# A change to a kernel

A Trainium2 kernel in raw Bass. Each change is traced through the code before it is run; then its result is given, and at the end why.

## The inputs

From the reference program:

~~~python
D_MODEL = 1024
BATCH = 1
SEQ = 512
DEPTH = 2
N_A_LAYERS = DEPTH // 2
N_B_LAYERS = DEPTH - N_A_LAYERS
D_SSM = D_MODEL
SSM_GROUP = 16
N_GROUPS = D_SSM // SSM_GROUP
STATE = 64
N_HEADS = 16
HEAD_DIM = 64
D_ATT = N_HEADS * HEAD_DIM
D_FF = 2816
CONV_W = 3
Q_BLOCK = 128
EPS = 1e-6
DT_MIN = 1e-3
DT_MAX = 1e-1
CTX_LEN = 256
GRID_W = 64
ROPE_BASE = 10000.0
GQA_HEADS = 8
GQA_KV_HEADS = 2
GQA_HEAD_DIM = 64
MLA_HEADS = 8
MLA_Q_RANK = 256
MLA_KV_RANK = 128
MLA_NOPE_DIM = 64
MLA_ROPE_DIM = 32
MLA_V_DIM = 64
ATTN_WIDTH = GQA_HEADS * GQA_HEAD_DIM + MLA_HEADS * MLA_V_DIM
ATTN_SPLITS = (GQA_HEADS * GQA_HEAD_DIM, GQA_KV_HEADS * GQA_HEAD_DIM, GQA_KV_HEADS * GQA_HEAD_DIM,
               MLA_Q_RANK, MLA_KV_RANK, MLA_ROPE_DIM, ATTN_WIDTH)
ATTN_IN = (GQA_HEADS + 2 * GQA_KV_HEADS) * GQA_HEAD_DIM + MLA_Q_RANK + MLA_KV_RANK + MLA_ROPE_DIM + ATTN_WIDTH
HY_WIDTH = D_MODEL
HY_ORDER = 2
HY_SHORT = 3
HY_BANDS = 16
HY_EMB = 1 + 2 * HY_BANDS
HY_FFN = 64
def setup_inputs(seed=0):
    out = dict(first_inputs(seed))
    for name, value in second_inputs(seed + 1).items():
        if name != "x":
            out[name + "_2"] = value
    return out
def setup_inputs(seed=0):
    import zlib
    import numpy as np
    out = dict(_drawn_inputs(seed))
    spreads = {}
    factors = {'norm_mix': 5.403,
     'norm_ffn': 2.794,
     'norm_kv': 5.363,
     'norm_final': 2.871,
     'ssm_a_re': 8.0,
     'ssm_b_re': 3.208,
     'ssm_b_im': 3.172,
     'ssm_c_re': 3.218,
     'ssm_c_im': 3.164,
     'ffn_conv_b': 8.0,
     'ctx_2': 3.129,
     'ada_b_2': 4.483,
     'norm_w_2': 4.952,
     'attn_q_norm_2': 8.0,
     'attn_k_norm_2': 8.0,
     'mla_q_norm_2': 8.0,
     'mla_kv_norm_2': 8.0,
     'hy_conv_b_2': 21.495,
     'hy_ffn_b1_2': 4.393,
     'hy_ffn_b2_2': 3.472,
     'hy_freq_2': 8.0}
    for name, (base, spread) in spreads.items():
        noise = np.random.default_rng([zlib.crc32(name.encode()), seed]).standard_normal(out[name].shape)
        drawn = base * np.exp(spread * noise) if base else spread * noise
        out[name] = __import__('jax').numpy.asarray(drawn.astype(out[name].dtype))
    for name, factor in factors.items():
        out[name] = (out[name] * factor).astype(out[name].dtype)
    return out
~~~

## The kernel

This version passes the check below. Parts that the changes do not touch are left out, as marked.

~~~python
from contextlib import ExitStack
import numpy as np
import concourse.bass as bass
from concourse import mybir
ALU = mybir.AluOpType
ACT = mybir.ActivationFunctionType
AX = mybir.AxisListType
F32 = mybir.dt.float32
F32R = mybir.dt.float32r
P = 128
D = 1024
KT = D // P
L = 512
LC = 256
LA = LC + L
F = 2816
FT = F // P
G, GS, ST = 64, 16, 64
GH = G // 2
# ... lines 20 to 46 left out
def build(nc, A, out):
    ctx = ExitStack()
    with ctx:
# ... lines 50 to 56 left out
        sq = sb("sq", 4 * L)
        rms = sb("rms", L)
# ... lines 59 to 62 left out
        with nc.sbuf_tensor("Hb", [P, KT * L], F32) as Hb, nc.sbuf_tensor("ring", [P, SLOTS * PANEL], F32) as ring, \
                nc.sbuf_tensor("big", [P, BIG], F32) as big:
# ... lines 65 to 78 left out
        def mat(n):
            return mats[:, MATS[n] * P:(MATS[n] + 1) * P]
# ... lines 81 to 86 left out
        S = {n: sem(n) for n in (
            "consts_in", "x_in0", "x_in1", "x_in2", "x_in3", "ssm_in", "sq_ready", "sq_used", "h_ready", "x_ready",
            "dve_step", "act_step", "pool_step", "ssm_par_act", "ba_ready", "pw_ready", "hid_one", "d_in", "ada_in0",
            "ada_in1", "w_hi", "w_lo", "w_read", "h_raw", "yt_hi", "h_hi", "h_lo", "gate_hi", "ada_step",
            "ada_sums", "masks_ready", "ca_ready", "bbz_ready", "x_states", "k_diag", "t_zero", "t_in0", "t_in_pool0", "t_in1", "t_in_pool1", "t_in2", "t_in_pool2", "t_in3", "t_in_pool3",
            "conv_base", "silu_ready", "ln_ready", "sp_raw", "cum_done", "s_lat",
# ... lines 93 to 106 left out
        def take(pe, key, bank=None, n=1, release=None):
            if bank is None:
                bank = turn[0] % 8
                turn[0] += 1
            for r in {last_release[b] for b in range(bank, bank + n)} - {None}:
                pe.wait_ge(*r)
            filled[bank] += 1
            if release is None:
                freed[bank] += 1
                release = (bank_free[bank], freed[bank])
            for b in range(bank, bank + n):
                last_release[b] = release
            assert key not in tile, key
            tile[key] = (bank, filled[bank], release)
            return psum[:, bank:bank + n, :] if n > 1 else psum[:, bank, :]
        def ps(key, n=1):
            b = tile[key][0]
            return psum[:, b:b + n, :] if n > 1 else psum[:, b, :]
        def full(key):
            return bank_full[tile[key][0]], tile[key][1]
        def free(key):
            return tile[key][2]
        def fills(ins, key):
            ins.then_inc(bank_full[tile[key][0]], 1)
# ... lines 131 to 177 left out
        def split_buf(name, k):
            return sq[:, (2 + k % 2) * L:(3 + k % 2) * L] if name == "nw1" else scr[:, (k % 4) * L:(k % 4 + 1) * L]
        NW1_ROWS = ((0, 1, 2), (3, 4, 5), (6, 7))
        SPLIT_AT = {n: KT * i for i, n in enumerate(("ffn0", "kv", "mix1", "ffn1", "nw1"))}
# ... lines 182 to 191 left out
        def bigv(at, w):
            return big[:, at:at + w]
        P1, P2, XS, CAO = 0, 8192, 16384, 20544
        BA = bigv(P1, 8192).rearrange("p (r g m) -> p r g m", r=2, g=GH)
        T = bigv(P1, 8192).rearrange("p (f q j g h) -> p f q j g h", f=2, q=2, j=CH, g=GH // 2)
        BT = bigv(P2, 8192).rearrange("p (r g m) -> p r g m", r=2, g=GH)
        KA = bigv(P2 + 4096, 4096).rearrange("p (q j g h) -> p q j g h", q=2, j=CH, g=GH // 2)
# ... lines 199 to 206 stand in the diff
        U = Hb[:, :].rearrange("p (g c) -> p g c", g=G)
        XST = bigv(XS, 65 * 64).rearrange("p (c r g) -> p c r g", c=65, r=2)
        CAR = bigv(CAO, 4608).rearrange("p (g j h) -> p g j h", g=GH, j=9)
        CAI = bigv(CAO + 4608, 4608).rearrange("p (g j h) -> p g j h", g=GH, j=9)
        BB = sq[:, 0:1024].rearrange("p (r g h) -> p r g h", r=2, g=GH)
        PW = sq[:, 1024:1600].rearrange("p (r j g) -> p r j g", r=2, j=9)
        RTMP = sq[:, 1600:1728].rearrange("p (a r g) -> p a r g", a=2, r=2)
        A8 = sq[:, 1728:1856].rearrange("p (a r g) -> p a r g", a=2, r=2)
        CC = scr[:, 0:1024].rearrange("p (r g h) -> p r g h", r=2, g=GH)
# ... lines 216 to 221 stand in the diff
        SM = small[:, :].rearrange("p (a g) -> p a g", g=32)
        HHI, HLO = (h[:, :].rearrange("p (k t) -> p k t", k=KT) for h in (h_hi, h_lo))
        FHI = f_hi[:, :].rearrange("p (k t) -> p k t", k=FT)
        FLO_T = f_lo[:, :].rearrange("p (k t) -> p k t", k=FT)
        LATE_HI, LATE_LO = (f_lo[:, at:at + KT * L].rearrange("p (k t) -> p k t", k=KT) for at in (3072, 3072 + KT * L))
        H_PARTS = {"ffn0": (LATE_HI, LATE_LO), "kv": (LATE_HI, LATE_LO), "mix1": (HHI, HLO), "ffn1": (HHI, HLO),
                   "nw1": (HHI, HLO), "wo2": (HHI, HLO),
# ... lines 229 to 237 left out
        R = rms[:, 0:L]
# ... lines 239 to 248 left out
        def ada_weights(j):
            v = (ffn_buf[:, 4 * L:4 * L + HALF], sq[:, 0:HALF])[j % 2] if ada_beside_up(j) else \
                ffn_buf[:, (j % 2) * HALF:(j % 2 + 1) * HALF]
            return v.rearrange("p (k n) -> p k n", k=KT)
        def ada_sums(j):
            v = sq[:, HALF:2 * HALF] if ada_beside_up(j) else ffn_buf[:, 2 * HALF:3 * HALF]
# ... lines 255 to 260 left out
        KQ = [v[:, 3 * L:4 * L] for v in (scr, sq)]
        def half(h):
            return slice(64 * (h % 2), 64 * (h % 2) + 64)
        ZW = 1280
        ZAT = (0, 512, 1024, 896)
        LN_ = [scr[:, 0:ZW], sq[:, 0:ZW]]
# ... lines 267 to 284 left out
        PR = [sq[:, 0:LA], sq[:, LA:2 * LA], bigv(4096 + 4 * LA, LA)]
# ... lines 286 to 296 left out
        KPE = Hb[:, 0:LA]
# ... lines 298 to 301 left out
        ZT = sq[:, :].rearrange("p (s n) -> p s n", s=4)
# ... lines 303 to 312 left out
        SILU_G = (rms[:, 0:L], sq[:, 0:L])
# ... lines 314 to 319 left out
        FSUM = [sq[:, 512 * i:512 * i + 512] for i in range(2)]
# ... lines 321 to 326 left out
        HID = (sq[:, 0:512], bigv(28672, 512))
# ... lines 328 to 384 left out
        def _(pe):
            n_sq = [0]
            nh = [0]
            def keep_clock(n, bank=None):
                b = turn[0] % 8 if bank is None else bank
                if n and last_release[b]:
                    pe.wait_ge(*last_release[b])
                for _ in range(n):
                    pe.matmul(psum[:, b, 0:256], mat("ident"), mats[:, 0:256], start=True, stop=True)
            def sum_product(o, w, v, first, last):
                for j in range(4):
                    i = pe.matmul(o[32 * j:32 * j + 32, 0:P], w, v[:, j * P:(j + 1) * P], start=first, stop=last,
                                  skip_group_check=True)
                return i
            def sums_before(name):
                o = take(pe, ("norm", name))
                pe.wait_ge(S["sq_sum"], sq_sums(name, KT - 2))
                ones = SUM_COLS[:, KT, :] if name == "nw0" else mat("ones")[:, 0:32]
# ... lines 403 to 405 left out
            def sums_last(name):
                pe.wait_ge(S["sq_ready"], SUMMED[name] + KT)
                n_sq[0] = SUMMED[name] + KT
                w = SUM_COLS[:, KT - 1, :] if name == "nw0" else mat("ones")[:, 0:32]
                fills(sum_product(ps(("norm", name)), w, sq_of(name, KT - 1), False, True), ("norm", name))
            def factor(name):
                def mid(t):
# ... lines 413 to 415 left out
                    if t == 1:
                        if name == "kv":
                            o = take(pe, ("rc", name))
                            pe.wait_ge(S["rn_ready"], WIDE_NORMS.index(name) + 1)
                            fills(pe.transpose(o[:, 0:P], rows_of(name), mat("ident")), ("rc", name))
                        spread(name)
                return mid
            def norm(name):
                src, n, m, _ = norm_src(name)
                o = take(pe, ("norm", name))
                for k in range(len(src)):
                    pe.wait_ge(S["sq_ready"], n_sq[0] + 1)
                    n_sq[0] += 1
                    if name in WIDE_NORMS:
                        for j in range(n // P):
                            i = pe.matmul(o[32 * j:32 * j + 32, 0:P], mat("ones")[:, 0:32],
                                          sq_of(name, k)[:, j * P:(j + 1) * P], start=k == 0, stop=k == len(src) - 1, skip_group_check=True)
                    else:
                        i = pe.matmul(o[:, 0:n], mat(m), sq[:, (k % 4) * L:(k % 4) * L + n], start=k == 0,
# ... lines 435 to 437 left out
                fills(i, ("norm", name))
                if name in WIDE_NORMS and name not in ("mix0", "ctx", "nw1"):
                    spread(name)
            def spread(name):
                key, r, n = ("rb", name), R_RELEASE.get(name), norm_src(name)[1]
                keep_clock(3 if name == "final2" else 0)
                o = take(pe, key, release=r and (S[r[0]], r[1]))
                pe.wait_ge(S["rn_ready"], WIDE_NORMS.index("nw0" if name == "final" else name) + 1)
                for j in range(n // P):
                    at = 32 * j + 16 * (name == "nw0")
                    pick = mat("ident")[0:n // 4, at:at + 1].broadcast_to([n // 4, P])
                    i = pe.matmul(o[:, j * P:(j + 1) * P], pick, rows_of(name), start=True, stop=True)
                fills(i, key)
            def x_release(base, m):
                return None if base is None else (S["x_ready"], base + m + 1)
            def lin(name, w, nb, src, kts=KT, wait=None, n=L, ms=2, x_base=None, beside=None):
                for p_ in range(nb):
                    s, wp = panel(pe, w[p_][:, :], kts)
                    for m in range(ms):
                        key = (name, ms * p_ + m)
                        o = take(pe, key, release=x_release(x_base, ms * p_ + m))
# ... lines 459 to 463 left out
                        fills(i, key)
# ... lines 465 to 469 left out
            for nb in range(4):
                s, wp = panel(pe, A["ssm_w_in"][nb][:, :], KT)
                for jt in range(2):
                    key = ("u", nb, jt)
                    o = take(pe, key, bank=(2 + 2 * nb + jt) % 4)
                    for jj in range(2):
                        for k in range(KT):
                            if nb == 0 and jt == 0 and jj == 0:
                                h_wait(k)
                            t0 = (2 * jt + jj) * P
                            i = pe.matmul(o[:, jj * 256:jj * 256 + 256], H[:, k, t0:t0 + P], wp[:, k, :],
                                          start=k == 0, stop=k == KT - 1)
                    fills(i, key)
                    if nb == 0 and jt == 0:
                        pe.wait_ge(S["consts_in"], 16)
                        norm("mix0")
                    if (nb, jt) == (1, 0):
                        o = take(pe, ("rb", "mix0"), bank=1)
                        pe.wait_ge(S["rn_ready"], 1)
# ... lines 489 to 508 stand in the diff
                o = take(pe, key)
                for i_ in range(4):
# ... lines 511 to 524 stand in the diff
                            c0 = (r * 4 + g_) * 64
                            i = pe.matmul(o[gh * 64:gh * 64 + 64, c0:c0 + 64],
                                          BT[:, r, 4 * t + g_, gh * 64:gh * 64 + 64],
                                          U[:, gh * GH + 4 * t + g_, :], start=True, stop=True)
                fills(i, key)
            for t in range(8):
                key = ("K", t)
                o = take(pe, key)
                if t == 0:
                    pe.wait_ge(S["ca_ready"], 1)
                    pe.wait_ge(S["bbz_ready"], 3)
                for g_ in range(4):
                    for r, ca in enumerate((CAR, CAI)):
                        i = pe.matmul(o[0:32, g_ * P:(g_ + 1) * P], BBZ[:, r, 4 * t + g_, :],
                                      ca[:, 4 * t + g_, 0:8, :].rearrange("p j h -> p (j h)"), start=r == 0, stop=r == 1)
                fills(i, key)
            tiles = [take(pe, ("Y", t)) for t in range(8)]
            for q in range(2):
                for gh in range(2):
                    pe.wait_ge(S[f"t_in{2 * q + gh}"], 64)
                    pe.wait_ge(S[f"t_in_pool{2 * q + gh}"], 64)
                    for t in range(4 * q, 4 * q + 4):
# ... lines 547 to 559 stand in the diff
                fills(i, ("Y", t))
            for m in range(8):
                key = ("YT", m)
                h0, ci = (m // 4) * 64, m % 4
                o = take(pe, key)
                if m == 0:
                    for t in range(8):
                        pe.wait_ge(*free(("Y", t)))
                for jo in range(CH):
                    i = pe.transpose(o[:, jo * 64:jo * 64 + 64], YTM[h0:h0 + 64, jo, ci * P:(ci + 1) * P],
                                     mat("ident")[h0:h0 + 64, h0:h0 + 64])
                fills(i, key)
            def lin_split(key_of, w, tiles, hi_wait, lo_wait, beside=None, x_base=None, h=(HHI, HLO), mid=None, row_last=False):
                h_of, l_of = [(lambda k, v=v: v[k] if isinstance(v, list) else v[:, k, :]) for v in h]
                for t in range(tiles):
                    key = key_of(t)
                    o = take(pe, key, release=x_release(x_base, t))
# ... lines 577 to 588 left out
                    fills(i, key)
# ... lines 590 to 602 left out
            def ada_turn(j):
                key = ("ada", j)
                o = take(pe, key)
                pe.wait_ge(S["ada_sums"], j + 1)
                for v in range(1 + (j < 24)):
                    i = pe.transpose(o[:, v * P:(v + 1) * P], ada_sums(j)[:, v, :], mat("ident"))
                fills(i, key)
            def ffn(l):
# ... lines 611 to 615 left out
                for m in range(KT):
                    key = (f"down{l}", m)
                    o = take(pe, key, release=x_release(8 + 16 * l, m))
                    for kc in range(3):
# ... lines 620 to 631 left out
                        else:
                            fills(i, key)
# ... lines 634 to 643 left out
            for c in range(2):
                tiles = [take(pe, ("v", c, t)) for t in range(4)]
                for q in range(4):
                    hi, lo = half_panel(pe, A["kv_v"][4 * c + q][:, :], KT)
                    hi, lo = (w.rearrange("p k n -> p (k n)").rearrange("p (k n) -> p k n", k=2) for w in (hi, lo))
                    for t in range(4):
                        for k in range(2):
                            kk, tok = 2 * q + k, slice(t * P, (t + 1) * P)
# ... lines 652 to 654 left out
                        if q == 3:
                            fills(i, ("v", c, t))
# ... lines 657 to 911 left out
            def filter_norm(u):
# ... lines 913 to 917 left out
                fills(i, key)
            def filters(u):
                for d, t in FILTERS:
                    key = ("f", u, d, t)
                    o = take(pe, key)
# ... lines 923 to 926 left out
                    fills(i, key)
# ... lines 928 to 933 left out
            for u in range(4):
                if u < 3:
                    filters(u + 1)
                for f in range(2):
                    for a, (tab, par) in enumerate(((FWDC, 0), (FWDC, 1), (FWDS, 0), (FWDS, 1))):
                        key = ("fs", u, f, a)
                        o = take(pe, key)
# ... lines 941 to 945 left out
                        fills(i, key)
                if u < 3:
                    filter_norm(u)
            def z_turn(o_, hf):
                for t in range(4):
                    key = ("zt", o_, hf, t)
                    o = take(pe, key)
                    for c in range(4):
                        k = 4 * hf + c
# ... lines 955 to 957 left out
                        i = pe.transpose(o[:, c * P:(c + 1) * P], Z0[:, k, p0:p0 + 255:2], mat("ident"))
                    fills(i, key)
            def z_spectrum(o_, hf, f):
                u = 4 * o_ + 2 * hf + f
                for a, (tab, par) in enumerate(((FWDC, 0), (FWDC, 1), (FWDS, 0), (FWDS, 1))):
                    key = ("sp", u, a)
                    o = take(pe, key)
                    for t in range(2):
                        if f == 0 and a in (0, 1):
                            pe.wait_ge(*free(("zt", o_, hf, 2 * par + t)))
                        i = pe.matmul(o, tab[:, 2 * par + t, f * P:(f + 1) * P],
                                      ZT[:, 2 * par + t, :], start=t == 0, stop=t == 1)
                    fills(i, key)
            def z_back(o_, hf):
                keys = [("y", o_, 4 * hf + c) for c in range(4)]
                for f in range(2):
                    for c in range(4):
                        if f == 0:
                            take(pe, keys[c])
                        o = ps(keys[c])
                        if c == 0:
                            pe.wait_ge(S["yw"], 2 * (2 * o_ + hf) + f + 1)
                        for par in range(2):
                            for q, tab in enumerate((INVC, INVS)):
# ... lines 982 to 984 left out
                        if f:
                            fills(i, keys[c])
# ... lines 987 to 1011 left out
        def _(sp):
            def put(dst, src, s):
                sp.dma_start(dst, src).then_inc(S[s], 16)
            put(SM[:, 0:3, :], A["ssm_a"][:, :, :], "ssm_in")
            put(cols[:, :], A["cols"][:, :], "cols_in")
            for i in range(2):
                put(X[:, 2 * i:2 * i + 2, :], A["x"][:, 2 * i:2 * i + 2, :], f"x_in{i}")
            for n, (src, dst, landed, after) in enumerate(loads):
                if n == 1:
                    for i in range(2, 4):
                        put(X[:, 2 * i:2 * i + 2, :], A["x"][:, 2 * i:2 * i + 2, :], f"x_in{i}")
                    put(BRAW[:, :, :, :], A["ssm_b"][:, :, :, :], "bc_in")
# ... lines 1024 to 1030 stand in the diff
                            for j in range(0, CH, 2):
                                put(T[16 * j:16 * j + 16, hf, q, j:CH, :, :], KA[16 * hf:16 * hf + 16, q, 0:CH - j, :, :],
                                    f"t_in{2 * q + hf}")
                if n == spectra_at[0]:
                    for u in range(8):
                        sp.wait_ge(S["spec_used"], u + 1)
                        put(spec[u // 4, (u // 2) % 2, u % 2], SPO[:, :], "spec_out")
                for w in after:
                    sp.wait_ge(*w)
                sp.dma_start(dst, src).then_inc(landed, 16)
            for i in range(4):
                sp.wait_ge(S["out_done"], 2 * i + 2)
                put(out[:, 2 * i:2 * i + 2, :], X[:, 2 * i:2 * i + 2, :], "result_out")
            sp.wait_ge(S["result_out"], 64)
        @block.scalar
        def _(act):
            steps = [0]
            def step(i):
                i.then_inc(S["act_step"], 1)
                steps[0] += 1
            def own():
                act.wait_ge(S["act_step"], steps[0])
            n_used, n_x = [0], [0]
            def norm(name, ready=None, then=None, mid=None):
# ... lines 1055 to 1059 left out
                for k, s in enumerate(src):
# ... lines 1061 to 1064 left out
                    act.activation(sq[:, (k % 4) * L:(k % 4) * L + n], s, ACT.Square).then_inc(S["sq_ready"], 1)
# ... lines 1066 to 1074 left out
                else:
                    dst, o = rms[:, 0:n], ps(("norm", name))[:, 0:n]
# ... lines 1077 to 1082 left out
            def evac(key, dst, src=None, func=ACT.Copy, **kw):
                act.wait_ge(*full(key))
                frees(act.activation(dst, ps(key) if src is None else src, func, **kw), key)
# ... lines 1086 to 1136 left out
            act.wait_ge(S["dve_step"], 1)
# ... lines 1138 to 1142 left out
            for nb in range(4):
                for jt in range(2):
                    key = ("u", nb, jt)
                    act.wait_ge(*full(key))
                    if nb == 0 and jt == 0:
                        act.wait_ge(*free(("rb", "mix0")))
                    for jj in range(2):
                        v = ps(key)[:, jj * 256:jj * 256 + 256].rearrange("p (g h) -> p g h", g=16)
                        i = act.activation(UTM[:, 16 * nb:16 * nb + 16, 2 * jt + jj, :], v, ACT.Copy,
                                           scale=R4[:, 2 * jt + jj:2 * jt + jj + 1])
                        if jj:
                            frees(i, key)
# ... lines 1155 to 1165 stand in the diff
                if t == 0:
                    act.wait_ge(*full(("U", 7)))
                frees(act.activation(XST[:, 1:65, :, 4 * t:4 * t + 4].rearrange("p c r g -> p r g c"),
                                     ps(key).rearrange("p (r g c) -> p r g c", r=2, g=4), ACT.Copy), key)
            for t in range(8):
                evac(("K", t), KA[0:32, t // 4, :, 4 * (t % 4):4 * (t % 4) + 4, :].rearrange("p j g h -> p g j h"),
                     src=ps(("K", t))[0:32, :].rearrange("p (g j h) -> p g j h", g=4, j=CH))
# ... lines 1173 to 1184 left out
            for m in range(8):
# ... lines 1186 to 1190 left out
                evac(("glu", 2 * m + 1), scr[:, (m % 2) * L:(m % 2 + 1) * L], func=ACT.Sigmoid)
# ... lines 1192 to 1321 left out
            def small_squares(i):
# ... lines 1323 to 1327 left out
                for k, s in enumerate(src):
                    act.activation(sq[:, k * L:k * L + n], s, ACT.Square).then_inc(S["sq_ready"], 1)
# ... lines 1330 to 1426 left out
            def spectrum_odd(u, f):
                act.wait_ge(S["spec_used"], 2 * u + f)
                for a in (1, 3):
                    evac(("fs", u, f, a), scr[:, (a // 2) * 512:(a // 2) * 512 + 512])
# ... lines 1431 to 1448 left out
            def z_turn(o_, hf):
                if 2 * o_ + hf:
                    act.wait_ge(*full(("sp", 4 * o_ + 2 * hf - 1, 3)))
                for t in range(4):
                    evac(("zt", o_, hf, t), ZT[:, t, :])
            def z_odd(u):
                if u:
                    act.wait_ge(S["cs_ready"], 2 * u)
                    act.wait_ge(*free(("sp", u - 1, 0)))
                    act.wait_ge(*free(("sp", u - 1, 2)))
                for a, i in ((1, 0), (3, 1)):
                    evac(("sp", u, a), OCS[:, i, :])
            def z_skip(o_, hf):
                act.wait_ge(*full(("zt", o_, hf, 3)))
                for k in range(4 * hf, 4 * hf + 4):
# ... lines 1464 to 1468 left out
            for n in range(32):
# ... lines 1470 to 1476 left out
                else:
                    if t >= 2:
                        act.wait_ge(S["gate2"], t - 1)
                    if t == 1:
                        act.wait_ge(*full(("sp", 7, 3)))
                    if t:
                        z_hi(t - 1)
                    evac(("zg", t), SILU_G[t % 2], func=ACT.Silu)
# ... lines 1485 to 1500 left out
        def _(pool):
            steps = [0]
            def step(i):
                i.then_inc(S["pool_step"], 1)
                steps[0] += 1
            def own():
                pool.wait_ge(S["pool_step"], steps[0])
            pool.wait_ge(S["bc_in"], 32)
            pool.wait_ge(S["pw_ready"], 1)
            for j in range(9):
                wr, wi = (PW[:, r, j, :].rearrange("p (g a) -> p g a", a=1).broadcast_to([P, GH, GS]) for r in range(2))
                cr, ci = CC[:, 0, :, :], CC[:, 1, :, :]
                step(pool.tensor_tensor(CAR[:, :, j, :], cr, wr, ALU.mult))
                step(pool.tensor_tensor(CT[:, 0, :, :], ci, wi, ALU.mult))
                own()
                step(pool.tensor_tensor(CAR[:, :, j, :], CAR[:, :, j, :], CT[:, 0, :, :], ALU.subtract))
                step(pool.tensor_tensor(CAI[:, :, j, :], cr, wi, ALU.mult))
                own()
                step(pool.tensor_tensor(CT[:, 1, :, :], ci, wr, ALU.mult))
                own()
                step(pool.tensor_tensor(CAI[:, :, j, :], CAI[:, :, j, :], CT[:, 1, :, :], ALU.add))
            own()
            for hf in range(2):
# ... lines 1524 to 1530 stand in the diff
            own()
            dg = CT[0:32, 0, :, :]
            pool.tensor_tensor(dg, eye.rearrange("p (a h) -> p a h", a=1).broadcast_to([32, GH, GS]),
                               scr[0:32, 0:GH].rearrange("p (g a) -> p g a", a=1).broadcast_to([32, GH, GS]), ALU.mult) \
                .then_inc(S["k_diag"], 1)
            pool.wait_ge(S["k_diag"], 1)
            for q in range(2):
                for t in range(4 * q, 4 * q + 4):
# ... lines 1539 to 1542 left out
                for hf in range(2):
                    for j in range(1, CH, 2):
                        pool.dma_start(T[16 * j:16 * j + 16, hf, q, j:CH, :, :], KA[16 * hf:16 * hf + 16, q, 0:CH - j, :, :]) \
                            .then_inc(S[f"t_in_pool{2 * q + hf}"], 16)
# ... lines 1547 to 1616 left out
            for a in range(2):
                own_, other = slice(64 * a, 64 * a + 64), slice(64 - 64 * a, 128 - 64 * a)
# ... lines 1619 to 1621 left out
            for t in range(4):
                for a in range(2):
                    own_, other = slice(64 * a, 64 * a + 64), slice(64 - 64 * a, 128 - 64 * a)
# ... lines 1625 to 1649 left out
            for u in range(4):
# ... lines 1651 to 1664 left out
                pool.sem_inc(S["abs_sum"], 1)
# ... lines 1666 to 1668 left out
        def _(dve):
            steps = [0]
            def step(i):
                i.then_inc(S["dve_step"], 1)
                steps[0] += 1
            def own():
                dve.wait_ge(S["dve_step"], steps[0])
# ... lines 1676 to 1688 left out
            def norm(name, gain, dst, shift=None, sig="h_ready"):
                src, n, _, _ = norm_src(name)
                r = inv_rms(name)
                for k, s in enumerate(src):
                    if shift is None:
                        STT(dst(k), s, gain(k), r, ALU.mult, ALU.mult).then_inc(S[sig], 1)
                    else:
                        step(STT(dst(k), s, gain(k), r, ALU.mult, ALU.mult))
                        if k:
                            dve.wait_ge(S["dve_step"], steps[0] - 1)
# ... lines 1699 to 1730 left out
            dve.sem_inc(S["arg_ready"], 1)
# ... lines 1732 to 1756 left out
            dve.sem_inc(S["pw_ready"], 1)
# ... lines 1758 to 1776 left out
            def bh(v):
                return v.rearrange("p (g a) -> p g a", a=1).broadcast_to([P, GH, GS])
# ... lines 1779 to 1791 left out
            for q, (s_, r_) in enumerate(((0, 0), (0, 0), (1, 1), (1, 1))):
# ... lines 1793 to 1804 left out
            dve.sem_inc(S["ba_ready"], 1)
            dve.wait_ge(S["consts_in"], 16)
            dve.tensor_copy(masks[:, 0, :], mat("ident")).then_inc(S["masks_ready"], 1)
            dve.tensor_copy(masks[:, 1, :], mat("later")).then_inc(S["masks_ready"], 1)
# ... lines 1809 to 1811 left out
            for hf in range(2):
                rr = slice(64 * hf, 64 * hf + 64)
                dve.tensor_copy(BBZ[rr, :, :, 16 * hf:16 * hf + 16].rearrange("p r g h -> p (r g) h"),
                                BB[rr, :, :, :].rearrange("p r g h -> p (r g) h")).then_inc(S["bbz_ready"], 1)
            for r_ in range(2):
                step(dve.tensor_copy(AP[:, r_, 0, 0, :], PW[:, r_, 8, :]))
            own()
            for w in (1, 2, 4, 8):
                lo, hi = slice(0, w), slice(w, 2 * w)
                re, im = AP[:, 0, :, 0, :], AP[:, 1, :, 0, :]
                p0, p1 = AP[:, 0, 0:w, 1, :], AP[:, 1, 0:w, 1, :]
# ... lines 1823 to 1830 left out
            for s_ in range(2):
                step(TS(AP[:, s_, :, 1, :], AP[:, s_, :, 0, :], -1.0 if s_ else 1.0, None, ALU.mult))
            dve.wait_ge(*full(("U", 7)))
            step(dve.memset(XST[:, 0, :, :], 0.0))
            for t in range(8):
                dve.wait_ge(*free(("V", t)))
            def first_power(a, n):
                return AP[:, a, 0, :, :].rearrange("p r g -> p (r g)").rearrange("p (b n) -> p b n", b=1) \
                    .broadcast_to([P, n, 64]).rearrange("p b (r g) -> p b r g", r=2)
            for j in range(1, SIZE):
                own()
                before, x = XST[:, j - 1:64:SIZE, :, :], XST[:, j:64:SIZE, :, :]
                step(TT(LOCAL[:, 0], before, first_power(0, BLOCKS), ALU.mult))
                step(TT(LOCAL[:, 1], before[:, :, ::-1, :], first_power(1, BLOCKS), ALU.mult))
                dve.wait_ge(S["dve_step"], steps[0] - 1)
                step(TT(x, x, LOCAL[:, 0], ALU.add))
                own()
                step(TT(x, x, LOCAL[:, 1], ALU.add))
            for b in range(1, BLOCKS):
                own()
                last, x = XST[:, SIZE * b - 1, :, :], XST[:, SIZE * b + SIZE - 1, :, :]
                step(TT(LOCAL[:, 0, 0], last, AP[:, 0, SIZE - 1, :, :], ALU.mult))
                step(TT(LOCAL[:, 1, 0], last[:, ::-1, :], AP[:, 1, SIZE - 1, :, :], ALU.mult))
                step(dve.tensor_copy(TURNED[:, b - 1], last[:, ::-1, :]))
                dve.wait_ge(S["dve_step"], steps[0] - 2)
# ... lines 1856 to 1876 stand in the diff
            for m in range(8):
                key = ("YT", m)
                dve.wait_ge(*full(key))
                dve.wait_ge(S["yt_hi"], m + 1)
                frees(TT(HLO[:, m, :].rearrange("p (c j) -> p j c", j=CH), ps(key).rearrange("p (j c) -> p j c", j=CH),
                         HHI[:, m, :].bitcast(F32).rearrange("p (c j) -> p j c", j=CH), ALU.subtract), key)
            def add_square(name, k):
# ... lines 1884 to 1970 left out
            def ada_finish():
                for j in range(48):
                    dve.wait_ge(*free(("ada", j)))
                for l in range(2):
                    n = 2 - l
                    av = ada[:, 48 * l:48 * l + 48].rearrange("p (m c) -> p m c", c=2)
                    bv = cols[:, COLS[f"adab{l}"]:COLS[f"adab{l}"] + 24].rearrange("p (m a) -> p m a", a=1) \
                        .broadcast_to([P, 24, n])
                    nv = cols[:, COLS[f"nw{l}"]:COLS[f"nw{l}"] + 8].rearrange("p (m a) -> p m a", a=1) \
                        .broadcast_to([P, 8, n])
# ... lines 1981 to 2123 left out
            dve.tensor_copy(NEGTRI, mat("negtri")).then_inc(S["neg_ready"], 1)
            dve.tensor_copy(NEGONES, mat("negones")).then_inc(S["neg_ready"], 1)
            for h in range(HEADS + 3):
                if h < HEADS:
                    for q, (lo, hi) in enumerate(SP_PARTS):
                        n = 2 * h + q + 1
                        dve.wait_ge(S["ln_ready"], n)
                        z, sp = z_of(h).rearrange("p b n -> p (b n)")[:, lo:hi], LN_[h % 2][:, lo:hi]
                        STT(sp, z, 0.0, sp, ALU.max, ALU.add).then_inc(S["sp_raw"], 1)
# ... lines 2133 to 2135 left out
                        dve.tensor_copy(SPH[:, lo:hi], sp).then_inc(S["sp_hi"], 1)
                        dve.wait_ge(S["sp_hi"], n)
                        TT(SPL[:, lo:hi], sp, SPH[:, lo:hi].bitcast(F32), ALU.subtract).then_inc(S["sp_lo"], 1)
# ... lines 2139 to 2186 left out
            def rope_queries(g):
                turned = scr[:, g * L:(g + 1) * L]
# ... lines 2189 to 2194 left out
                TT(QPE[g], QPE[g], turned, ALU.add).then_inc(S["roped"], 1)
            def rope_key():
                k_, turned = KPE[64:96, LC:LA], scr[64:96, 0:L]
# ... lines 2198 to 2201 left out
                TT(k_, k_, turned, ALU.add).then_inc(S["kpe_ready"], 1)
# ... lines 2203 to 2210 left out
            def sm_inv(n):
# ... lines 2212 to 2217 left out
                TS(DIAG[:, n % 8, :], mat("ident"), inv, None, ALU.mult).then_inc(S["diag"], 1)
# ... lines 2219 to 2290 left out
            def filter_norm(u):
# ... lines 2292 to 2294 left out
                if u:
                    dve.wait_ge(S["dve_step"], inv_step[0])
# ... lines 2297 to 2323 left out
            for u in range(4):
                if u < 3:
                    decay(u + 1)
                for f in range(2):
# ... lines 2328 to 2343 left out
                    dve.sem_inc(S["spec_used"], 1)
# ... lines 2345 to 2361 left out
            def z_products(u):
# ... lines 2363 to 2366 left out
                dve.wait_ge(*free(("sp", u, 0)))
                dve.wait_ge(*free(("sp", u, 2)))
# ... lines 2369 to 2375 left out
            def z_sums(u, after):
# ... lines 2377 to 2379 left out
                dve.wait_ge(S["dve_step"], after[0])
                step(TT(pr, pr, pq, ALU.subtract))
                real = steps[0]
                dve.wait_ge(S["dve_step"], after[1])
# ... lines 2384 to 2389 left out
                dve.wait_ge(S["dve_step"], real)
                step(TT(YW[:, f, 0, :], pr[:, 0], pr[:, 1], ALU.add))
                step(TT(YW[:, f, 1, :], pr[:, 0], pr[:, 1], ALU.subtract))
                dve.wait_ge(S["dve_step"], imag)
# ... lines 2394 to 2396 left out
                dve.sem_inc(S["yw"], 1)
# ... lines 2398 to 2575 left out
~~~

## The check

Each version is built for the chip and then run in the instruction-level simulator with its race detector on. The run must end, and the outputs must be finite and agree with the reference within bounds. A version can fail by a data race, a semaphore race, a deadlock, NaN or inf, wrong values, a read of memory that it has not written, or a refusal by the build. The simulator fills memory that was never written with NaN and refuses most reads of bytes that still belong to an earlier tile.

## Change 1, to the kernel above

~~~diff
--- before.py
+++ after.py
@@ -199,8 +199,8 @@
         BLOCKS, SIZE = 4, NC_ // 4
         AP = ring[:, 3 * PANEL:3 * PANEL + 2048].rearrange("p (a j r g) -> p a j r g", a=2, j=SIZE, r=2)
         LOCAL = bigv(P2 + 1536, 512).rearrange("p (a b r g) -> p a b r g", a=2, b=BLOCKS, r=2)
-        ADDED = [bigv(P2 + 2048 + 960 * i, 960).rearrange("p (j r g) -> p j r g", j=SIZE - 1, r=2) for i in range(2)]
-        TURNED = bigv(P2, 192).rearrange("p (b r g) -> p b r g", b=BLOCKS - 1, r=2)
+        ADDED = [sq[:, 1024 * i:1024 * i + 960].rearrange("p (j r g) -> p j r g", j=SIZE - 1, r=2) for i in range(2)]
+        TURNED = rms[:, P:P + 192].rearrange("p (b r g) -> p b r g", b=BLOCKS - 1, r=2)
         BBZ = ring[:, 2 * PANEL:3 * PANEL].rearrange("p (r g h) -> p r g h", r=2, g=GH)
         YTM = bigv(P2, 4096).rearrange("p (j n) -> p j n", j=CH)
         UTM = bigv(XS, 4096).rearrange("p (g j h) -> p g j h", g=G, j=4)
@@ -216,6 +216,8 @@
         CT = scr[:, 1024:2048].rearrange("p (r g h) -> p r g h", r=2, g=GH)
         BRAW = bigv(P2, 1024).rearrange("p (r g h) -> p r g h", r=2, g=GH)
         PTMP = bigv(P2 + 1024, 256).rearrange("p (r a g) -> p r a g", r=2, a=4)
+        BT_ORDER = [8 * r + t for t in range(8) for r in range(2)]
+        U_ORDER = [4 * r + t for t in range(4) for r in range(2)]
         BB_PS = psum[:, 4:6, :].rearrange("p r (g h) -> p r g h", g=GH)
         BTMP = psum[:, 6:8, :].rearrange("p r (g h) -> p r g h", g=GH)
         R4 = small[:, 632:636]
@@ -489,20 +491,7 @@
                         fills(pe.transpose(o[:, 0:P], rows_of("mix0"), mat("ident")), ("rb", "mix0"))
                 panel_done(s, full(key))
             nh[0] += 8
-            for t in range(8):
-                key = ("U", t)
-                if t == 0:
-                    for nb in range(4):
-                        for jt in range(2):
-                            pe.wait_ge(*free(("u", nb, jt)))
-                o = take(pe, key, bank=t % 4)
-                for g_ in range(8):
-                    for jp in range(2):
-                        i = pe.matmul(o[jp * 64:jp * 64 + 64, g_ * 64:g_ * 64 + 64],
-                                      UTM[:, 8 * t + g_, :, :].rearrange("p j h -> p (j h)"), mat("ident")[:, jp:P:2],
-                                      start=True, stop=True)
-                fills(i, key)
-            for t in range(16):
+            for t in BT_ORDER:
                 key = ("bt", t)
                 if t == 0:
                     pe.wait_ge(S["ba_ready"], 1)
@@ -511,14 +500,27 @@
                     r, g = t // 8, (t % 8) * 4 + i_
                     i = pe.transpose(o[:, i_ * P:(i_ + 1) * P], BA[:, r, g, :], mat("ident"))
                 fills(i, key)
+            for t in U_ORDER:
+                key = ("U", t)
+                if t == 0:
+                    for nb in range(4):
+                        for jt in range(2):
+                            pe.wait_ge(*free(("u", nb, jt)))
+                o = take(pe, key)
+                for g_ in range(8):
+                    for jp in range(2):
+                        i = pe.matmul(o[jp * 64:jp * 64 + 64, g_ * 64:g_ * 64 + 64],
+                                      UTM[:, 8 * t + g_, :, :].rearrange("p j h -> p (j h)"), mat("ident")[:, jp:P:2],
+                                      start=True, stop=True)
+                fills(i, key)
             for t in range(8):
                 key = ("V", t)
                 o = take(pe, key)
-                if t == 0:
-                    for q in range(8):
-                        pe.wait_ge(*free(("U", q)))
-                    for q in range(16):
-                        pe.wait_ge(*free(("bt", q)))
+                if t % 2 == 0:
+                    pe.wait_ge(*free(("U", t // 2)))
+                    pe.wait_ge(*free(("U", 4 + t // 2)))
+                pe.wait_ge(*free(("bt", t)))
+                pe.wait_ge(*free(("bt", 8 + t)))
                 for r in range(2):
                     for g_ in range(4):
                         for gh in range(2):
@@ -547,13 +549,14 @@
                         for g_ in range(4):
                             pe.matmul(tiles[t][gh * 64:gh * 64 + 64, g_ * P:(g_ + 1) * P], U[:, gh * GH + 4 * t + g_, :],
                                       T[:, gh, q, :, 4 * (t % 4) + g_, :], start=g_ == 0, stop=False, skip_group_check=True)
-            pe.wait_ge(S["x_states"], 1)
             for t in range(8):
+                if t % 4 == 0:
+                    pe.wait_ge(S["x_states"], t // 4 + 1)
                 for g_ in range(4):
                     gi = 4 * t + g_
-                    for gh in range(2):
-                        h0 = gh * 64
-                        for r, ca in enumerate((CAR, CAI)):
+                    for r, ca in enumerate((CAR, CAI)):
+                        for gh in range(2):
+                            h0 = gh * 64
                             i = pe.matmul(tiles[t][h0:h0 + 64, g_ * P:(g_ + 1) * P], XST[h0:h0 + 64, 0:64, r, gi],
                                           ca[h0:h0 + 64, gi, 1:9, :].rearrange("p j h -> p (j h)"),
                                           start=False, stop=r == 1, skip_group_check=True)
@@ -1024,7 +1027,7 @@
                     put(CC[:, :, :, :], A["ssm_c"][:, :, :, :], "bc_in")
                     put(mats[:, :], A["mats"][:, :], "consts_in")
                 if n == lags_at[0]:
-                    sp.wait_ge(S["t_zero"], 1)
+                    sp.wait_ge(S["t_zero"], 8)
                     for q in range(2):
                         sp.wait_ge(S["k_diag"], 2 + q)
                         for hf in range(2):
@@ -1155,11 +1158,13 @@
                         else:
                             step(i)
                             own()
-            for t in range(8):
-                evac(("U", t), U[:, 8 * t:8 * t + 8, :].rearrange("p g c -> p (g c)"))
-            for t in range(16):
+            for t in BT_ORDER:
                 r, g = t // 8, (t % 8) * 4
                 evac(("bt", t), BT[:, r, g:g + 4, :].rearrange("p g m -> p (g m)"), scale=1.0 - 2.0 * r)
+            for t in U_ORDER:
+                if t == 0:
+                    act.wait_ge(*full(("u", 3, 1)))
+                evac(("U", t), U[:, 8 * t:8 * t + 8, :].rearrange("p g c -> p (g c)"))
             for t in range(8):
                 key = ("V", t)
                 act.wait_ge(*full(key))
@@ -1524,7 +1529,9 @@
                 pool.dma_start(scr[16 * hf:16 * hf + 16, 0:GH], A["ssm_d"][:, hf * GH:(hf + 1) * GH]).then_inc(S["d_in"], 16)
             pool.sem_inc(S["ca_ready"], 1)
             pool.wait_ge(*full(("bt", 15)))
-            pool.memset(bigv(P1, 8192), 0.0).then_inc(S["t_zero"], 1)
+            for i in range(8):
+                pool.memset(bigv(P1 + 1024 * i, 1024), 0.0).then_inc(S["t_zero"], 1)
+            pool.wait_ge(S["t_zero"], 8)
             pool.wait_ge(S["d_in"], 32)
             eye = scr[0:32, 64:80]
             step(pool.tensor_tensor(eye, mat("ident")[0:32, 0:16], mat("ident")[0:32, 16:32], ALU.add))
@@ -1856,21 +1863,22 @@
                 step(TT(x, x, LOCAL[:, 0, 0], ALU.add))
                 own()
                 step(TT(x, x, LOCAL[:, 1, 0], ALU.add))
-            for b in range(1, BLOCKS):
-                last = XST[:, SIZE * b - 1, :, :].rearrange("p r g -> p (r g)")
-                turned = TURNED[:, b - 1, :, :].rearrange("p r g -> p (r g)")
-                x = XST[:, SIZE * b:SIZE * b + SIZE - 1, :, :].rearrange("p j r g -> p j (r g)")
-                own()
-                for a, v in enumerate((last, turned)):
-                    step(TT(ADDED[a].rearrange("p j r g -> p j (r g)"),
-                            AP[:, a, 0:SIZE - 1, :, :].rearrange("p j r g -> p j (r g)"),
-                            v.rearrange("p (j n) -> p j n", j=1).broadcast_to([P, SIZE - 1, 64]), ALU.mult))
-                dve.wait_ge(S["dve_step"], steps[0] - 1)
-                step(TT(x, x, ADDED[0].rearrange("p j r g -> p j (r g)"), ALU.add))
-                own()
-                step(TT(x, x, ADDED[1].rearrange("p j r g -> p j (r g)"), ALU.add))
-            own()
-            dve.sem_inc(S["x_states"], 1)
+            dve.wait_ge(S["ca_ready"], 1)
+            for hf in range(2):
+                gs = slice(16 * hf, 16 * hf + 16)
+                for b in range(1, BLOCKS):
+                    last, turned = XST[:, SIZE * b - 1, :, gs], TURNED[:, b - 1, :, gs]
+                    x = XST[:, SIZE * b:SIZE * b + SIZE - 1, :, gs]
+                    own()
+                    for a, v in enumerate((last, turned)):
+                        step(TT(ADDED[a][:, :, :, gs], AP[:, a, 0:SIZE - 1, :, gs],
+                                v.rearrange("p (j r) g -> p j r g", j=1).broadcast_to([P, SIZE - 1, 2, 16]), ALU.mult))
+                    dve.wait_ge(S["dve_step"], steps[0] - 1)
+                    step(TT(x, x, ADDED[0][:, :, :, gs], ALU.add))
+                    own()
+                    step(TT(x, x, ADDED[1][:, :, :, gs], ALU.add))
+                own()
+                dve.sem_inc(S["x_states"], 1)
             def adac(l, part, k, c=0):
                 o = 48 * l + (8 * part + k) * 2 + c
                 return ada[:, o:o + 1]
~~~

### Trace

1. Hunks in order.
   - ADDED moves from `big` to `sq` columns 0:960 and 1024:1984. TURNED moves to `rms` columns 128:320.
   - BT_ORDER and U_ORDER are new.
   - PE: the U block moves after the bt block, both take new orders, and U takes its banks from `turn`. The V waits become per tile.
   - PE: Y waits on `x_states` 1 and then 2, and its r and gh loops swap.
   - SP: the `t_zero` wait goes from 1 to 8.
   - ACT: bt is evacuated before U, with a new wait on `full(("u", 3, 1))`.
   - Pool: one memset becomes eight, followed by a wait for 8.
   - DVE: it waits for `ca_ready`, then the ADDED loop runs twice over halves of g, incrementing `x_states` each time.

2. Orders. BT_ORDER is 0,8,1,9,...,7,15 and U_ORDER is 0,4,1,5,2,6,3,7. PE and ACT iterate the same lists, so no cross-engine reversal arises. The waits that name a last tile are `full(("bt", 15))` in Pool and `full(("U", 7))` in ACT and DVE. Tiles 15 and 7 are still last in their lists. The Trainium skill's TensorE page says matmuls complete in program order, so these waits still mean that all BA and all UTM reads are done. The `t == 0` guards fire on the first element of both lists. Closed.

3. Banks. `u` uses explicit banks 0 to 3. bt advances `turn` by 16 and U now by 8, so later tiles keep their bank numbers modulo 8. Could U or bt land on banks 4 to 7 while DVE still uses `BB_PS` or `BTMP` there? bt runs first, and its first trip waits `pe.wait_ge(S["ba_ready"], 1)` before `take`. U follows on the same queue, so it is behind that wait too. The DVE lines between are partly left out, but `ba_ready` is the gate that bt already relied on for those banks. On banks 0 to 3, bt's first `take` waits for the last release, which is a `u` tile freed by ACT in a loop that precedes both new loops. No cycle appears: ACT finishes `u`, then bt, then U, as PE issues them.

4. Do U's operands hold? UTM is written by ACT's `u` evacuation, and PE waits `free(("u", nb, jt))` for all eight. Later bt frees on the same bank only raise a monotone count; ACT makes them after the `u` frees, so a larger count cannot mean less progress. U's destination is `Hb`, which the `u` matmuls read as H. `full(("U", t))` already puts PE past them, and `act.wait_ge(*full(("u", 3, 1)))` repeats it.

5. V's narrowed waits. V(t) reads `BT[:, r, 4 * t + g_, ...]` for r 0 and 1. bt tile 8r+t writes groups 4t to 4t+3 of half r, so tiles t and 8+t are exactly those needed. V(t) reads U groups 4t+g_ and 32+4t+g_. U tile k holds groups 8k to 8k+7, so tiles t//2 and 4+t//2 are needed.
   - t=0: U0, U4, bt0, bt8.
   - t=3: the groups are 12-15 and 44-47, in U1 and U5; both were waited for at t=2.
   - t=7: U3 and U7 were waited for at t=6; bt7 and bt15 are waited for at t=7.
   
   XST overlies UTM, and ACT waits for `full(("U", 7))` before the first V evacuation. KA overlies the upper half of BT, but K evacuations need `full(("K", t))`, which follows every V matmul on PE.

6. T memset. T and BA share P1. `full(("bt", 15))` covers every transpose of BA. Eight pieces of 1024 cover P1 to P1+8192, each incrementing by 1. SP waits for 8 and Pool waits for 8 before its own DMAs into T, so a partial count admits neither. No other `t_zero` waiter is printed.

7. ADDED in `sq`. Columns 0:960 overlay BB; 1024:1984 overlay PW, RTMP and A8. The extent 1984 fits in 4*L = 2048. Pool reads PW in the nine-trip CAR/CAI loop. Can DVE overwrite PW too early? Pool executes `own()` after that loop and only then `pool.sem_inc(S["ca_ready"], 1)`; DVE has `dve.wait_ge(S["ca_ready"], 1)` first. Pool waits nothing on DVE's later steps before that increment, so there is no deadlock. DVE's own reads of PW into AP are stepped and followed by `own()`. The BBZ reads of BB are far earlier on DVE. The VectorE page says a next op does not start until the previous pipe empties, except an unheld one; the later `own()` waits on subsequent DVE steps also separate them.

8. TURNED in `rms`. Columns 128:320 fit in L = 512. They are written by `TURNED[:, b - 1]` copies for b=1..3, under the same name, and read after an `own()`. The mix0 norm's rows pass through a PE transpose issued before U, and DVE has already waited for `full(("U", 7))`. What else touches rms columns 128:320 meanwhile is not printed.

9. Half loop on DVE. `last` is XST 15, 31, 47; x covers 16:31, 32:47, 48:63. The block ends are not modified by this loop. Shapes: output, AP slice and broadcast are all [P, 15, 2, 16]. `XST[:, c, :, gs]` is [P, 2, 16], rearranged with j=1 to [P, 1, 2, 16] and broadcast. Each operand has three free dims, as `before[:, :, ::-1, :]` has; the engine's tensor-tensor layout takes three. Dependency steps: after two multiplies, `steps[0] - 1` waits for ADDED[0]; `own()` before the second add covers ADDED[1] and the in-place x. The next trip starts with `own()`, covering reuse of ADDED. Closed.

10. `x_states` split. The first increment follows `own()` with groups 0 to 15 final. PE's t=0..3 read gi 0..15; at t=4 the wait is 2, and gi 16..31 are read. While PE reads the first groups, DVE writes only `gs` 16:32: disjoint elements of the same rows. Y tiles 0 to 3 can now fill early, letting YTM at P2..P2+4096 be written while DVE runs half two. Does half two still use that region? ADDED and TURNED have left it, and LOCAL (P2+1536) was last read in the earlier loop, completed before the first increment. AP is in ring slot 3 and still read in half two. Any panel load into that slot gated by `x_states` at 1 would collide; the list of loads and its gates is left out, so nothing printed shows this.

11. Y reordering. For each `g_`, r=0 for both gh, then r=1 for both. Each accumulates onto the T products with start=False, so order inside the sum only changes rounding. The last matmul remains r=1, gh=1, and `fills` attaches there. The two gh outputs lie in different quadrants of the bank, so the row tiles do not meet in one bank and quadrant.

12. Weighing. No certain fault follows from the printed lines. The riskiest access is ADDED[1] over PW, closed by `dve.wait_ge(S["ca_ready"], 1)` behind Pool's `own()`. The early YTM write is closed by moving ADDED and TURNED. Remaining doubt is a left-out gate on `x_states` for ring slot 3, or an unseen user of `sq` or `rms`, which would be a data race. The version is expected to pass.

Verdict before the run: it passes the check (chance of passing: 82 in 100).

### Result

The version passed the check. It also gave the right result on a Trainium2 chip.

## Why change 1 passed

A near version failed with a data race:

~~~text
RaceCondition: Single-core race (core 0)
WRITE(big) without proper synchronization with prior op READ(big) which is DVE instruction #251, but this WRITE is only synchronized with DVE instructions through #244.
Prior Instruction I-15532 : DVE TensorTensor wait:S[dve_step]>=234 out=[dt.float32@big_set+18448:[[29760, 128], [32, 30], [1, 16]]] in=[dt.float32@big_set+18448:[[29760, 128], [32, 30], [1, 16]], dt.float32@big_set+10256:[[29760, 128], [32, 30], [1, 16]]] op=AluOpType.add  update:S[dve_step]++1
[cut]
~~~

From that version to this one:

~~~diff
--- before.py
+++ after.py
@@ -200,6 +200,6 @@
         AP = ring[:, 3 * PANEL:3 * PANEL + 2048].rearrange("p (a j r g) -> p a j r g", a=2, j=SIZE, r=2)
         LOCAL = bigv(P2 + 1536, 512).rearrange("p (a b r g) -> p a b r g", a=2, b=BLOCKS, r=2)
-        ADDED = [bigv(P2 + 2048 + 960 * i, 960).rearrange("p (j r g) -> p j r g", j=SIZE - 1, r=2) for i in range(2)]
-        TURNED = bigv(P2, 192).rearrange("p (b r g) -> p b r g", b=BLOCKS - 1, r=2)
+        ADDED = [sq[:, 1024 * i:1024 * i + 960].rearrange("p (j r g) -> p j r g", j=SIZE - 1, r=2) for i in range(2)]
+        TURNED = rms[:, P:P + 192].rearrange("p (b r g) -> p b r g", b=BLOCKS - 1, r=2)
         BBZ = ring[:, 2 * PANEL:3 * PANEL].rearrange("p (r g h) -> p r g h", r=2, g=GH)
         YTM = bigv(P2, 4096).rearrange("p (j n) -> p j n", j=CH)
@@ -1864,4 +1864,5 @@
                 own()
                 step(TT(x, x, LOCAL[:, 1, 0], ALU.add))
+            dve.wait_ge(S["ca_ready"], 1)
             for hf in range(2):
                 gs = slice(16 * hf, 16 * hf + 16)
~~~

The weak point is the split of `x_states`. After the first `dve.sem_inc(S["x_states"], 1)`, PE finishes Y tiles 0 to 3, and their results can go to `YTM` at `P2` while DVE still runs the second half.

In the near version `ADDED` lay in the same region. The message's input `big_set+10256` is 8192 + 2048 + 16, which is `ADDED[0]` from g = 16. The output 18448 is 16384 + 32·64 + 16, so the trip is hf = 1, b = 2. Each half has 12 DVE operations. With #251 as the first add of that trip, #244 ends the first half, which is exactly what the writer was ordered after. The writer is cut from the message; a Y evacuation into `YTM` is likely.

This version puts `ADDED` in `sq` and `TURNED` in `rms`, so the second half touches nothing under `YTM`. The new place holds `PW`, which Pool reads. `dve.wait_ge(S["ca_ready"], 1)` holds DVE until Pool's `own()` has covered its CAR/CAI loop. The move without that wait was not run.

The rule comes from the code and the message: a count raised halfway orders a writer only after the first half.

The trace in hindsight. The forecast was right. Step 11 is loose: each output still adds r = 0 before r = 1, so the swap does not change even the rounding. Step 10 decided it: it saw that Y tiles 0 to 3 can fill `YTM` during the second half and that `ADDED` and `TURNED` no longer lie there. Step 7 closed the new place, `PW` against Pool's reads, through `ca_ready`. Step 8, on other users of `rms` columns 128 to 320, and the ring slot 3 doubt in step 10 rested on left-out lines; the clean run with the race detector settles both for the simulator. Step 3 also leaned partly on left-out DVE lines for `BB_PS` and `BTMP`.

To carry over. When one completion count is split so that a consumer starts after the first half, list every scratch buffer the second half still uses and check it against what that consumer's successors write. If scratch moves to a new place, find who last reads the old contents there and which wait covers it.
